# Start-up order of input loads and first normalised blocks, and the queue and semaphores for the last tile's output stores

A Trainium2 kernel in raw Bass for eight cores, reviewed for correctness before it was run.

## The reference

~~~python
import jax, jax.numpy as jnp
from jax import lax
import numpy as np
D_MODEL = 1024
BATCH = 4
SEQ = 8192
DEPTH = 2
CHUNK = 64
N_EVEN = (DEPTH + 1) // 2
N_ODD = DEPTH // 2
A_WIDTH = D_MODEL // 2
A_HEADS = 4
A_HEAD_DIM = A_WIDTH // A_HEADS
A_BLOCK = 128
B_WIDTH = D_MODEL // 2
POOL_WINDOWS = (2, 4, 8, 16)
B_GROUPS = len(POOL_WINDOWS)
B_GROUP_DIM = B_WIDTH // B_GROUPS
EVEN_IN = 2 * A_WIDTH + B_WIDTH
EVEN_MIX = A_WIDTH + B_WIDTH
C_WIDTH = D_MODEL // 2
C_KERNEL = 31
D_WIDTH = D_MODEL // 2
D_KERNEL = 3
ODD_IN = 2 * C_WIDTH + 3 * D_WIDTH
ODD_MIX = C_WIDTH + D_WIDTH
D_FF = -(-8 * D_MODEL // (3 * 256)) * 256
EPS = 1e-6
kernel_name = "hybrid_gmlp_pool_conformer_shortconv_trunk"
def rmsnorm(x, g):
    xf = x.astype(jnp.float32)
    y = xf * lax.rsqrt(jnp.mean(xf * xf, axis=-1, keepdims=True) + EPS)
    return (y * g.astype(jnp.float32)).astype(x.dtype)
def layernorm(x, g, b):
    xf = x.astype(jnp.float32)
    mu = jnp.mean(xf, axis=-1, keepdims=True)
    var = jnp.mean(jnp.square(xf - mu), axis=-1, keepdims=True)
    y = (xf - mu) * lax.rsqrt(var + EPS)
    return (y * g.astype(jnp.float32) + b.astype(jnp.float32)).astype(x.dtype)
def causal_depthwise_conv(x, w):
    k, c = w.shape
    return lax.conv_general_dilated(
        x, w[:, None, :].astype(x.dtype), window_strides=(1,), padding=[(k - 1, 0)],
        dimension_numbers=("NWC", "WIO", "NWC"), feature_group_count=c)
def mixer_a(u, v, w_s, b_s, ln_g, ln_b):
    bsz, s, _ = u.shape
    v = layernorm(v, ln_g, ln_b).reshape(bsz, s // A_BLOCK, A_BLOCK, A_HEADS, A_HEAD_DIM)
    pos = jnp.arange(A_BLOCK)
    mask = (pos[:, None] // CHUNK) >= (pos[None, :] // CHUNK)
    w = jnp.where(mask[None], w_s, jnp.zeros_like(w_s))
    sv = jnp.einsum("hij,bnjhd->bnihd", w, v) + b_s.T[None, None, :, :, None]
    return u * sv.reshape(bsz, s, A_WIDTH)
def mixer_b(x, w_pool, scale):
    bsz, s, _ = x.shape
    xf = x.astype(jnp.float32)
    csum = jnp.cumsum(xf, axis=1)
    t = jnp.arange(s)
    outs = []
    for gi, win in enumerate(POOL_WINDOWS):
        sl = slice(gi * B_GROUP_DIM, (gi + 1) * B_GROUP_DIM)
        cg = csum[..., sl]
        shifted = jnp.pad(cg, ((0, 0), (win, 0), (0, 0)))[:, :s]
        cnt = jnp.minimum(t + 1, win).astype(jnp.float32)[None, :, None]
        outs.append((cg - shifted) / cnt - xf[..., sl])
    pooled = jnp.stack(outs, axis=2).astype(x.dtype)
    y = jnp.einsum("bsgc,gcd->bsgd", pooled, w_pool).reshape(bsz, s, B_WIDTH)
    return y * scale
def mixer_c(a, g, w_dw, b_dw, ln_g, ln_b):
    h = a * jax.nn.sigmoid(g)
    h = causal_depthwise_conv(h, w_dw) + b_dw
    h = layernorm(h, ln_g, ln_b)
    return jax.nn.silu(h)
def mixer_d(bg, cg, xin, w_dw):
    return bg * causal_depthwise_conv(cg * xin, w_dw)
def swiglu(h, wg, wu, wd):
    return (jax.nn.silu(h @ wg) * (h @ wu)) @ wd
def setup_inputs(seed: int = 0) -> dict:
    key = jax.random.key(seed)
    ks = jax.random.split(key, 24)
    f = jnp.float32
    def nrm(k, shape, fan_in):
        return jax.random.normal(k, shape, f) * (fan_in ** -0.5)
    def gain(k, shape):
        return jnp.ones(shape, f) + 0.02 * jax.random.normal(k, shape, f)
    def small(k, shape):
        return 0.02 * jax.random.normal(k, shape, f)
    return {
        "x": jax.random.normal(ks[0], (BATCH, SEQ, D_MODEL), f),
        "even_w_in": nrm(ks[1], (N_EVEN, D_MODEL, EVEN_IN), D_MODEL),
        "even_w_out": nrm(ks[2], (N_EVEN, EVEN_MIX, D_MODEL), EVEN_MIX),
        "a_w_s": nrm(ks[3], (N_EVEN, A_HEADS, A_BLOCK, A_BLOCK), A_BLOCK),
        "a_b_s": gain(ks[4], (N_EVEN, A_HEADS, A_BLOCK)),
        "a_ln_g": gain(ks[5], (N_EVEN, A_WIDTH)),
        "a_ln_b": small(ks[6], (N_EVEN, A_WIDTH)),
        "b_w_pool": nrm(ks[7], (N_EVEN, B_GROUPS, B_GROUP_DIM, B_GROUP_DIM), B_GROUP_DIM),
        "b_scale": gain(ks[8], (N_EVEN, B_WIDTH)),
        "odd_w_in": nrm(ks[9], (N_ODD, D_MODEL, ODD_IN), D_MODEL),
        "odd_w_out": nrm(ks[10], (N_ODD, ODD_MIX, D_MODEL), ODD_MIX),
        "c_w_dw": nrm(ks[11], (N_ODD, C_KERNEL, C_WIDTH), C_KERNEL),
        "c_b_dw": small(ks[12], (N_ODD, C_WIDTH)),
        "c_ln_g": gain(ks[13], (N_ODD, C_WIDTH)),
        "c_ln_b": small(ks[14], (N_ODD, C_WIDTH)),
        "d_w_dw": nrm(ks[15], (N_ODD, D_KERNEL, D_WIDTH), D_KERNEL),
        "norm_mix_g": gain(ks[16], (DEPTH, D_MODEL)),
        "norm_ffn_g": gain(ks[17], (DEPTH, D_MODEL)),
        "ffn_w_gate": nrm(ks[18], (DEPTH, D_MODEL, D_FF), D_MODEL),
        "ffn_w_up": nrm(ks[19], (DEPTH, D_MODEL, D_FF), D_MODEL),
        "ffn_w_down": nrm(ks[20], (DEPTH, D_FF, D_MODEL), D_FF),
        "final_norm_g": gain(ks[21], (D_MODEL,)),
    }
def reference(x, even_w_in, even_w_out, a_w_s, a_b_s, a_ln_g, a_ln_b, b_w_pool, b_scale,
              odd_w_in, odd_w_out, c_w_dw, c_b_dw, c_ln_g, c_ln_b, d_w_dw,
              norm_mix_g, norm_ffn_g, ffn_w_gate, ffn_w_up, ffn_w_down, final_norm_g):
    h = x
    for layer in range(DEPTH):
        hn = rmsnorm(h, norm_mix_g[layer])
        if layer % 2 == 0:
            e = layer // 2
            z = hn @ even_w_in[e]
            za = jax.nn.gelu(z[..., :2 * A_WIDTH])
            u, v = za[..., :A_WIDTH], za[..., A_WIDTH:]
            zb = z[..., 2 * A_WIDTH:]
            ya = mixer_a(u, v, a_w_s[e], a_b_s[e], a_ln_g[e], a_ln_b[e])
            yb = mixer_b(zb, b_w_pool[e], b_scale[e])
            h = h + jnp.concatenate([ya, yb], axis=-1) @ even_w_out[e]
        else:
            o = layer // 2
            z = hn @ odd_w_in[o]
            ca = z[..., :C_WIDTH]
            cgt = z[..., C_WIDTH:2 * C_WIDTH]
            off = 2 * C_WIDTH
            dbg = z[..., off:off + D_WIDTH]
            dcg = z[..., off + D_WIDTH:off + 2 * D_WIDTH]
            dxin = z[..., off + 2 * D_WIDTH:]
            yc = mixer_c(ca, cgt, c_w_dw[o], c_b_dw[o], c_ln_g[o], c_ln_b[o])
            yd = mixer_d(dbg, dcg, dxin, d_w_dw[o])
            h = h + jnp.concatenate([yc, yd], axis=-1) @ odd_w_out[o]
        h = h + swiglu(rmsnorm(h, norm_ffn_g[layer]), ffn_w_gate[layer], ffn_w_up[layer],
                       ffn_w_down[layer])
    return rmsnorm(h, final_norm_g)
~~~

## The kernel before

This version passed the check below.

Parts that the change does not touch are left out, as marked.

~~~python
import numpy as np
from contextlib import ExitStack
import concourse.bass as bass
import concourse.mybir as mybir
from concourse.bass_utils import run_bass_kernel_spmd
F32 = mybir.dt.float32
BF16 = mybir.dt.bfloat16
AF = mybir.ActivationFunctionType
ALU = mybir.AluOpType
NCORES = 8
BATCH = 4
SEQ = 8192
D = 1024
DFF = 2816
KC = D // 128
FC = DFF // 128
T = 512
EPS = 1e-6
POOL_WINDOWS = (2, 4, 8, 16)
CK = 31
DK = 3
SLOT = 4096
NSLOT = 5
W = T + 32
JOINT = 0
KPARTS = ((0, 8), (8, 15), (15, 22))
# ... lines 27 to 36 left out
UNITS = _weight_units()
UNIT_AT = {u: i for i, u in enumerate(UNITS)}
class Op:
    __slots__ = ("eng", "fn", "is_dma", "dsem", "dcount", "deps", "signal", "sigidx", "idx", "rawwait")
class Prog:
    ENG = ("pe", "act", "dve", "pool", "sp")
# ... lines 43 to 48 left out
    def _add(self, eng, fn, reads, writes, is_dma=False, dsem=None):
# ... lines 50 to 56 left out
        if is_dma:
            self.dma_tot[dsem] = self.dma_tot.get(dsem, 0) + 16
            op.dcount = self.dma_tot[dsem]
        deps = {}
# ... lines 61 to 66 left out
        for k in rd:
            w = self.last_w.get(k)
            if w is not None:
                deps[w.idx] = ("raw", w)
        for k in wr:
            w = self.last_w.get(k)
            if w is not None and w.idx not in deps:
                deps[w.idx] = ("raw" if (isinstance(k, tuple) and k[0] == "ps") else "waw", w)
            for r in self.readers.get(k, ()):
                if r.idx not in deps:
                    deps[r.idx] = ("war", r)
# ... lines 78 to 89 left out
    def dve(self, fn, reads=(), writes=()):
        return self._add("dve", fn, reads, writes)
    def pool(self, fn, reads=(), writes=()):
        return self._add("pool", fn, reads, writes)
    def dma(self, eng, fn, dsem, reads=(), writes=()):
        return self._add(eng, fn, reads, writes, is_dma=True, dsem=dsem)
    def raw_wait(self, eng, dsem, value):
        op = self._add(eng, None, (), ())
        op.rawwait = (dsem, value)
        return op
    def finalize(self):
# ... lines 101 to 124 left out
        self.need = need
    def emit(self, eng_name, eng, esem, dsems, final_waits=()):
        waited = {}
        for op, lst in zip(self.ops, self.need):
# ... lines 129 to 131 left out
            for d in lst:
# ... lines 133 to 135 left out
                else:
                    key = ("e", d.eng)
                    val = d.sigidx
                if val > req.get(key, 0):
                    req[key] = val
            for key, val in req.items():
                if waited.get(key, 0) >= val:
                    continue
                waited[key] = val
                sem = dsems[key[1]] if key[0] == "d" else esem[key[1]]
                eng.wait_ge(sem, val)
            if op.rawwait is not None:
                eng.wait_ge(dsems[op.rawwait[0]], op.rawwait[1])
                continue
            ins = op.fn(eng)
            if op.is_dma:
                ins.then_inc(dsems[op.dsem], 16)
            elif op.signal:
                ins.then_inc(esem[op.eng], 1)
        for key, val in final_waits:
            sem = dsems[key[1]] if key[0] == "d" else esem[key[1]]
            eng.wait_ge(sem, val)
def build_nc(tpc):
# ... lines 159 to 173 left out
def _build(tpc, order, seen):
    assert tpc % T == 0
    NT = tpc // T
    NBLK = T // 128
    nrows = 128 + tpc
    nc = bass.Bass("TRN2", target_bir_lowering=False)
    def din(name, shape, dt=F32):
        return nc.dram_tensor(name, list(shape), dt, kind="ExternalInput")
# ... lines 182 to 187 left out
    bsbc_d = din("bsbc", [128, 512])
    wpool_d = din("wpool", [128, 512])
    pgen_d = din("pgen", [128, 512])
    pfirst_d = din("pfirst", [128, 512])
    pprev_d = din("pprev", [128, 64])
    cw_d = din("cw", [128, 4 * CK])
    dw_d = din("dw", [128, 4 * DK])
    cvec_d = din("cvec", [128, 12])
    ident_d = din("ident", [128, 128])
    out_d = nc.dram_tensor("out", [tpc, D], F32, kind="ExternalOutput")
    P = Prog()
    es = ExitStack()
    def sb(name, shape, dt):
        return es.enter_context(nc.sbuf_tensor("sb_" + name, list(shape), dt))
    ident = sb("ident", [128, 128], BF16)
    ones = sb("ones", [128, 128], BF16)
    small = sb("small", [128, 4], F32)
    wsT = sb("wsTb", [128, 4, 128], BF16)
    avec = sb("avec", [128, 12], F32)
    Bc = sb("Bc", [128, 4, 128], F32)
    wpool = sb("wpoolb", [128, 4, 128], BF16)
    pgen = sb("pgenb", [128, 4, 128], BF16)
    pfirst = sb("pfirstb", [128, 4, 128], BF16)
    pprev = sb("pprevb", [128, 4, 16], BF16)
    cw = sb("cw", [128, 4 * CK], F32)
    dw = sb("dw", [128, 4 * DK], F32)
    cvec = sb("cvec", [128, 12], F32)
    hb = [sb(f"h{i}", [128, NBLK, D], F32) for i in range(3)]
    NHN = 4
    hA = sb("hA", [128, KC, W], BF16)
    hB = sb("hB", [128, KC, T], BF16)
    actT = sb("actT", [128, FC, W], BF16)
    mixE = sb("mixE", [128, KC, W], BF16)
    mixO = sb("mixO", [128, KC, T], BF16)
    hc = sb("hc", [128, 4, W], BF16)
    pb = sb("pb", [128, 2, W], BF16)
    hnt = [sb(f"hnt{i}", [128, D], BF16) for i in range(NHN)]
    hnt.append(pb[:].rearrange("p r w -> p (r w)")[:, 0:D])
    pcar = sb("pcar", [128, 4, 2], BF16)
    pooled = mixE[:, 4:8, :]
    zbt = [sb(f"zbt{i}", [128, 512], BF16) for i in range(3)]
    NF = 10
    Fall = sb("Fall", [128, NF, W], F32)
    Fp = [Fall[:, i, :] for i in range(NF)]
    acc = sb("acc", [128, 4, T], F32)
    gbuf = [sb(f"g{i}", [128, D], F32) for i in range(2)]
    stats = sb("stats", [128, 6 * 8], F32)
    mv = sb("mv", [128, 2 * 8], F32)
    rsd = sb("rsd", [128, 24], F32)
    wring = [sb(f"wr{i}", [128, SLOT], BF16) for i in range(NSLOT)]
    psb = [es.enter_context(nc.psum_tensor(f"ps{i}", [128, 512], F32)) for i in range(8)]
    bank_ctr = [0]
    held = set()
    def next_bank():
        while bank_ctr[0] % 8 in held:
            bank_ctr[0] += 1
        b = bank_ctr[0] % 8
        bank_ctr[0] += 1
        return b
    esem = {e: es.enter_context(nc.semaphore(f"sem_{e}")) for e in ("pe", "act", "dve", "pool")}
    dsem_names = ["c", "c2", "cc", "ci", "g0", "g1"] + [f"x{i}" for i in range(3 * NBLK)] + [f"ost{i}" for i in range(4)]
    dsem_names += [f"t{i}" for i in range(NHN)]
    dsem_names += [f"{k}{i}" for i in range(NSLOT) for k in ("w", "k", "l")]
    dsems = {n: es.enter_context(nc.semaphore(f"dsem_{n}")) for n in dsem_names}
    P.group_sems = {"c", "c2", "cc"}
    def kF(i):
        return ("F", i)
    def cload(dst_ap, src_ap, key, sem="c"):
        P.dma("sp", lambda e, d=dst_ap, s=src_ap: e.dma_start(out=d, in_=s), sem, writes=[key])
    def ccast(dst_ap, src_ap, key, sem="cc"):
        P.dma("pool", lambda e, d=dst_ap, s=src_ap: e.dma_start(out=d, in_=s), sem, writes=[key])
    def load_rows(dst, r0, n, keys):
        s = keys[0][1] * NBLK + keys[0][2]
        P.dma("sp", lambda e, d=dst, r=r0, n=n: e.dma_start(out=d, in_=x_d.ap()[r:r + n, :]), f"x{s}", writes=keys)
    def hkeys(buf, blk):
        return [("h", buf, blk, 0), ("h", buf, blk, 1)]
    def load_tile(t):
        for b in range(NBLK):
            load_rows(hb[t % 3][:, b, :], 128 + t * T + b * 128, 128, hkeys(t % 3, b))
    units = order["u"] if order is not None else []
    kept = {}
    unit_pos = [0]
    released = [0]
    issued = [0]
    uses = {}
    def unit_src(u):
        kind = u[0]
        if kind == "kn":
            return [(0, KC, u[4])]
        if kind == "gu":
            return [(0, KC, 256), (2048, KC, 256)]
        return [(0, u[4] - u[3], 512)]
    def issue_load(pos):
        if order is None or pos >= len(units):
            return
        u = units[pos]
        s = pos % NSLOT
        parts = unit_src(u)
        total = sum(k * n for _, k, n in parts)
        n_before = units[:pos].count(u)
        if u in kept and kept[u][1] <= n_before:
            P.dma("sp", lambda e, d=wring[s][:, 0:total], a=kept[u][0]: e.dma_start(out=d, in_=a.ap()), f"l{s}",
                  reads=[("kept", u)], writes=[("w", s, 0), ("w", s, 1)])
            return
        P.dma("pool", lambda e, d=wring[s][:, 0:total], a=w_d.ap()[UNIT_AT[u]][:, 0:total]: e.dma_start(out=d, in_=a),
              f"w{s}", writes=[("w", s, 0), ("w", s, 1)])
    hold = []
    def lookahead():
        while not hold and issued[0] < released[0] + NSLOT:
            issue_load(issued[0])
            issued[0] += 1
    def use(u):
        pos = unit_pos[0]
        unit_pos[0] += 1
        seen["u"].append(u)
        s = pos % NSLOT
        lookahead()
        parts = unit_src(u)
        nth = uses.get(u, 0)
        uses[u] = nth + 1
        if nth == _keep_use(u) and units.count(u) > nth + 1:
            total = sum(k * n for _, k, n in parts)
            kt = nc.dram_tensor(f"kept{len(kept)}", [128, total], BF16, kind="Internal")
            kept[u] = (kt, nth + 1)
            P.dma("sp", lambda e, d=kt, a=wring[s][:, 0:total]: e.dma_start(out=d.ap(), in_=a), f"k{s}",
                  reads=[("w", s, 0), ("w", s, 1)], writes=[("kept", u)])
        views = [wring[s][:, off:off + k * n].rearrange("p (k n) -> p k n", k=k) for off, k, n in parts]
# ... lines 315 to 322 left out
    def load_g(i):
        s = g_pos[0] % 2
        g_pos[0] += 1
        P.dma("sp", lambda e, s=s, i=i: e.dma_start(out=gbuf[s][:], in_=grow_d.ap()[i]), f"g{s}", writes=[("g", s)])
        return s
    gq = []
    def next_g(gi):
        flush_g()
        seen["g"].append(gi)
        if order is None:
            return 0
        i, s = gq.pop(0)
        assert i == gi, (i, gi)
        return s
# ... lines 337 to 350 left out
    def rstd_from(var_ap, np_, key, out_col):
        P.pool(lambda e: e.tensor_tensor(out=rsd[0:np_, out_col:out_col + 1], in0=var_ap, in1=small[0:np_, 0:1],
                                         op=ALU.add), reads=[key, "small"], writes=[("rsd", out_col)])
        P.pool(lambda e: e.tensor_tensor(out=rsd[0:np_, out_col:out_col + 1], in0=rsd[0:np_, out_col:out_col + 1],
                                         in1=small[0:np_, 1:2], op=ALU.pow),
               reads=[("rsd", out_col), "small"], writes=[("rsd", out_col)])
    def hnkeys(s):
        return [("hnt", s)] if s < NHN else [("pb", 0), ("pb", 1)]
    def norm_square(hap, keys, np_, slot=None):
        s = hn_ctr[0] % NHN if slot is None else slot
        r = rs_ctr[0] % 8
# ... lines 362 to 364 left out
        junk = hnt[s]
        P.act(lambda e: e.activation(out=junk[0:np_, :], in_=hap, func=AF.Square, scale=1.0 / 32,
                                     accum_out=rsd[0:np_, 8 + r:9 + r]),
              reads=keys, writes=hnkeys(s) + [("ss", r)])
        rstd_from(rsd[0:np_, 8 + r:9 + r], np_, ("ss", r), r)
        return s, r
    def norm_scale(hap, keys, np_, gs, s, r, dst=None, dkeys=None):
        P.dve(lambda e: e.scalar_tensor_tensor(out=dst if dst is not None else hnt[s][0:np_, :], in0=hap,
                                               scalar=rsd[0:np_, r:r + 1], in1=gbuf[gs][0:np_, :],
                                               op0=ALU.mult, op1=ALU.mult),
              reads=keys + [("rsd", r), ("g", gs)], writes=dkeys if dst is not None else hnkeys(s))
    def by_dma(t, gi):
        return (t >= 4 and gi < 2) or (t >= 3 and gi == 2) or (2 <= t < NT - 1 and gi == 3)
    def dma_transpose(s, dsts):
        (ap, c0, n, keys), = dsts
        P.dma("sp", lambda e: e.dma_start_transpose(out=ap, in_=hnt[s][0:128, :]), f"t{s}", reads=hnkeys(s), writes=keys)
    def norm_transpose(s, np_, dsts):
        bk = next_bank()
        pt = psb[bk][:].bitcast(BF16).rearrange("p (c t) -> p c t", c=KC)
        for c in range(KC):
            P.pe(lambda e, c=c: e.transpose(pt[:, c, 0:np_], hnt[s][0:np_, c * 128:(c + 1) * 128], ident[0:np_, 0:np_]),
                 reads=hnkeys(s) + ["ident"], writes=[("ps", bk)])
        for ap, c0, n, keys in dsts:
            P.act(lambda e, ap=ap, c0=c0, n=n: e.activation(out=ap, in_=pt[:, :, c0:c0 + n], func=AF.Copy),
                  reads=[("ps", bk)], writes=keys)
    def colsA(b):
# ... lines 391 to 407 left out
    def blocks_of(t):
        return (["halo"] if t == 0 else []) + list(range(NBLK))
    def emix(t):
        return mixO if t == 1 else mixE
# ... lines 412 to 419 left out
    def vn_of(t, b):
        if t > 1:
            return hnt[b][:, 0:512], [("hnt", b)]
        i = NBLK if b == "halo" else b
        if t == 0:
            blk, q = (2, i) if i < 4 else (3, 0)
            return hb[2][:, blk, q * 256:(q + 1) * 256].bitcast(BF16), [("h", 2, blk, q // 2)]
        return hc[:, b, 0:512], [("hc", b)]
    def act_home(t, fc):
        if t == 1 and fc < 4 * JOINT:
            q = fc % 4
            return hb[2][:, 2 + fc // 4, q * 256:(q + 1) * 256].bitcast(BF16), 0, [("h", 2, 2 + fc // 4, q // 2)]
        return actT[:, fc, :], (32 if t == 1 else 0), [("act", fc)]
    assert NT > 1
    HALO128 = hb[2][:, 0, :]
    HALO32 = hb[2][0:32, 1, :]
    def h_of(t, b):
        if b == "halo":
            return HALO32, hkeys(2, 1), 32
        return hb[t % 3][:, b, :], hkeys(t % 3, b), 128
    A_KEYS = [("A", b) for b in ["halo"] + list(range(NBLK))]
    B_KEYS = [("B", b) for b in range(NBLK)]
    def akeys(t):
        return A_KEYS if t == 0 else A_KEYS[1:]
    def norm_tasks(t, gi, gs=None):
        if gs is None:
            gs = next_g(gi)
        todo = []
        for b in (list(range(NBLK)) if gi == 3 else blocks_of(t)):
            hap, keys, np_ = h_of(t, b)
            if gi == 0 and b == "halo":
                hap, keys, np_ = HALO128, hkeys(2, 0), 128
            box = []
            slot = NHN if b == "halo" and gi > 0 else None
            def square(hap=hap, keys=keys, np_=np_, box=box, slot=slot):
                box.extend(norm_square(hap, keys, np_, slot))
            def scale(hap=hap, keys=keys, np_=np_, box=box):
                norm_scale(hap, keys, np_, gs, box[0], box[1])
            if gi == 3:
                dst = [(hB[:, :, b * 128:(b + 1) * 128], 0, np_, [("B", b)])]
# ... lines 460 to 468 left out
            if by_dma(t, gi):
                def scale(hap=hap, keys=keys, np_=np_, box=box, dst=dst):
                    norm_scale(hap, keys, np_, gs, box[0], box[1])
                    dma_transpose(box[0], dst)
                def trans():
                    pass
            todo.append((square, scale, trans))
        return todo
    def pipelined(todo, between=None):
        n = len(todo)
        for i in range(n + 2):
            if i < n:
                todo[i][0]()
            if 0 < i <= n:
                todo[i - 1][1]()
            if i > 1:
                todo[i - 2][2]()
                if between is not None:
                    between(i - 2)
    def split_norm(t, gi):
        todo = norm_tasks(t, gi)
        for k in range(2):
            for x in todo:
                x[k]()
        prefetch_g()
        return [x[2] for x in todo]
    def staged(todo):
        at = [0]
        def step():
            i = at[0]
            at[0] += 1
            for k in range(3):
                if 0 <= i - k < len(todo):
                    todo[i - k][k]()
        return step
    def proj_fm(view, wk, oc, rhs, rkeys, seg):
# ... lines 505 to 521 left out
    v_pend = []
    def even_v(t, b, view, wk):
        bk = e_tm(t, b, view, wk)
        i = st_ctr[0] % 8
# ... lines 526 to 539 left out
    def v_rest():
        while v_pend:
            v_pend.pop(0)()
    def even_u(t, view, wk):
        ua, uk = ugate(t)
# ... lines 545 to 593 left out
    def pool_rest():
        if pend:
            pooling(*pend.pop())
    def pool_map(t):
        mix = emix(t)
# ... lines 599 to 607 left out
    U_V, U_U, U_Z = (("kn", "in0", None, c, 512) for c in (512, 0, 1024))
    def in_even(ts, first=None):
        (view,), wk = use(U_V)
        for t in ts:
            if first is not None:
                first(t, view, wk)
            else:
                for b in blocks_of(t):
                    even_v(t, b, view, wk)
        v_rest()
        done()
# ... lines 619 to 650 left out
    def add_residual(t, b, half, bk, np_):
        hap, keys, _ = h_of(t, b)
        P.dve(lambda e: e.tensor_tensor(out=hap[:, half * 512:(half + 1) * 512], in0=psb[bk][0:np_, :],
                                        in1=hap[:, half * 512:(half + 1) * 512], op=ALU.add),
              reads=[("ps", bk), keys[half]], writes=[keys[half]])
    def out_block(t, b, half, view, wk, mix, cols, mkeys):
# ... lines 657 to 661 left out
    def out_odd(t, after=None):
        views = both_halves("out1")
        for b in range(NBLK):
            for half, (view, wk) in enumerate(views):
                out_block(t, b, half, view, wk, mixO, slice(b * 128, (b + 1) * 128), MO_KEYS)
# ... lines 667 to 709 left out
    def ffn_down(t, lead, half, mid=None, each=None):
        blocks = blocks_of(t) if lead == 0 else list(range(NBLK))
        def lhs(k, b):
            if lead == 0:
# ... lines 714 to 717 left out
        if each is not None:
            views = []
            for k0, k1 in KPARTS:
                (view,), wk = use(("down", lead, half, k0, k1))
                views += [(view[:, k - k0, :], wk) for k in range(k0, k1)]
            for b in blocks:
                bk = next_bank()
                np_ = 32 if b == "halo" else 128
                for k in range(FC):
                    ap, keys = lhs(k, b)
                    mm(psb[bk][0:np_, :], ap, views[k][0], k == 0, k == FC - 1, views[k][1] + keys, bk)
                add_residual(t, b, half, bk, np_)
                each(b)
            done(len(KPARTS))
            return
        bks = [next_bank() for _ in blocks]
        held.update(bks)
        for pi, (k0, k1) in enumerate(KPARTS):
            (view,), wk = use(("down", lead, half, k0, k1))
            for k in range(k0, k1):
                for b, bk in zip(blocks, bks):
                    np_ = 32 if b == "halo" else 128
                    ap, keys = lhs(k, b)
                    mm(psb[bk][0:np_, :], ap, view[:, k - k0, :], k == 0, k == FC - 1, wk + keys, bk)
            done()
            if mid is not None:
                mid(pi)
        held.difference_update(bks)
        for b, bk in zip(blocks, bks):
            add_residual(t, b, half, bk, 32 if b == "halo" else 128)
    bg = []
    def pump(n):
        for _ in range(n):
            if bg:
                bg.pop(0)()
    def in_odd(t, rate, late=()):
        late = list(late)
# ... lines 755 to 794 left out
        for c in range(4):
# ... lines 796 to 815 left out
                    op0=ALU.mult, op1=ALU.add),
                    reads=[("pb", r), "dw", kF(c)], writes=[kF(c)])
            P.act(lambda e, c=c, r=r: e.activation(out=pcar[:, c, :], in_=pb[:, r, T + 30:W], func=AF.Copy),
                  reads=[("pb", r)], writes=[("pcar", c)])
            pump(rate[1])
            if c > 1 and late:
                late.pop(0)()
        done(2)
        (v_b,), wb = use(("kn", "in1", None, 1024, 512))
        for c in range(4):
            bk, p = proj_fm(v_b, wb, c, hA, ak[-NBLK:], (32, W))
            P.dve(lambda e, p=p, c=c: e.tensor_tensor(out=mixO[:, 4 + c, :], in0=p, in1=Fp[c][:, 0:T], op=ALU.mult),
                  reads=[("ps", bk), kF(c)], writes=[("mO", 4 + c)])
            pump(rate[2])
            if late:
                late.pop(0)()
        done()
    def ln_copies():
        for c in range(4):
            P.act(lambda e, c=c: e.activation(out=hB[:, c, :], in_=acc[:, c, :], func=AF.Copy),
                  reads=[("acc", c)], writes=B_KEYS)
            P.act(lambda e, c=c: e.activation(out=hB[:, 4 + c, :], in_=acc[:, c, :], func=AF.Square),
                  reads=[("acc", c)], writes=B_KEYS)
    def ln_rest():
        b1 = next_bank()
        for c in range(4):
            mm(psb[b1][:], ones[:], hB[:, c, :], c == 0, c == 3, ["ones"] + B_KEYS, b1)
        b2 = next_bank()
        for c in range(4):
            mm(psb[b2][:], ones[:], hB[:, 4 + c, :], c == 0, c == 3, ["ones"] + B_KEYS, b2)
        mean, msq, var, rstd = (Fp[i][:, 0:T] for i in (4, 5, 6, 7))
        P.dve(lambda e: e.tensor_scalar(out=mean, in0=psb[b1][:], scalar1=1.0 / 512, scalar2=None, op0=ALU.mult),
              reads=[("ps", b1)], writes=[kF(4)])
        P.dve(lambda e: e.tensor_tensor(out=msq, in0=mean, in1=mean, op=ALU.mult), reads=[kF(4)], writes=[kF(5)])
        P.dve(lambda e: e.scalar_tensor_tensor(out=var, in0=psb[b2][:], scalar=1.0 / 512, in1=msq, op0=ALU.mult,
                                               op1=ALU.subtract),
              reads=[("ps", b2), kF(5)], writes=[kF(6)])
        P.act(lambda e: e.activation(out=msq, in_=var, func=AF.Sqrt, bias=small[:, 0:1]),
              reads=[kF(6), "small"], writes=[kF(5)])
        P.dve(lambda e: e.reciprocal(out=rstd, in_=msq), reads=[kF(5)], writes=[kF(7)])
        for c in range(4):
            t1 = c % 2
            ft = Fp[t1][:, 0:T]
            P.dve(lambda e, c=c, ft=ft: e.tensor_tensor(out=ft, in0=acc[:, c, :], in1=mean, op=ALU.subtract),
                  reads=[("acc", c), kF(4)], writes=[kF(t1)])
            P.dve(lambda e, ft=ft: e.tensor_tensor(out=ft, in0=ft, in1=rstd, op=ALU.mult),
                  reads=[kF(t1), kF(7)], writes=[kF(t1)])
            P.act(lambda e, c=c, ft=ft: e.activation(out=mixO[:, c, :], in_=ft, func=AF.Silu, scale=cvec[:, 4 + c:5 + c],
                                                     bias=cvec[:, 8 + c:9 + c]),
                  reads=[kF(t1), "cvec"], writes=[("mO", c)])
    ost_ctr = [0]
    def final_out(t, stages=None):
        gs = next_g(4)
        def one(b):
            hap, keys, _ = h_of(t, b)
            n, r = norm_square(hap, keys, 128)
            norm_scale(hap, keys, 128, gs, n, r, hap, keys)
            s = ost_ctr[0] % 4
            ost_ctr[0] += 1
            r0 = t * T + b * 128
            P.dma("pool", lambda e, hap=hap, r0=r0: e.dma_start(out=out_d.ap()[r0:r0 + 128, :], in_=hap), f"ost{s}",
                  reads=keys, writes=[("out", t, b)])
        if stages is not None:
            stages(one)
        else:
            for b in range(NBLK):
                one(b)
        prefetch_g()
    MO_KEYS = [("mO", c) for c in range(KC)]
    P.pool(lambda e: e.memset(small[:, 0:1], EPS), writes=["small"])
    P.pool(lambda e: e.memset(small[:, 1:2], -0.5), writes=["small"])
    P.dve(lambda e: e.memset(ones[:], 1.0), writes=["ones"])
    load_rows(HALO128, 0, 128, hkeys(2, 0))
    prefetch_g()
    flush_g()
    ccast(ident[:], ident_d.ap(), "ident", "ci")
    issue_load(0)
    issued[0] = 1
    load_rows(hb[0][:, 0, :], 128, 128, hkeys(0, 0))
    P.raw_wait("sp", "w0", 16)
    for b in range(1, NBLK):
        load_rows(hb[0][:, b, :], 128 + b * 128, 128, hkeys(0, b))
    hold.append(1)
    def start_next():
        for dst, src, key in ((wpool, wpool_d, "wpool"), (pgen, pgen_d, "pgen"), (pfirst, pfirst_d, "pfirst"),
                              (pprev, pprev_d, "pprev")):
            ccast(dst[:].rearrange("p g d -> p (g d)"), src.ap(), key)
        issue_load(1)
        issued[0] = 2
        cload(avec[:], avec_d.ap(), "avec")
        cload(Fp[8][:, 0:512], wsT_d.ap(), kF(8))
        cload(Fp[9][:, 0:128], maskT_d.ap(), kF(9))
        cload(Fp[7][:, 0:512], bsbc_d.ap(), kF(7))
        load_tile(1)
    def start_rest():
        hold.clear()
        lookahead()
        load_rows(HALO32, 96, 32, hkeys(2, 1))
        cload(cw[:], cw_d.ap(), "cw", "c2")
        cload(dw[:], dw_d.ap(), "dw", "c2")
        cload(cvec[:], cvec_d.ap(), "cvec", "c2")
        prefetch_g()
        flush_g()
    g0 = next_g(0)
    def prepare_spatial():
        onesf = Fp[6][:, 0:128]
        P.dve(lambda e: e.memset(onesf, 1.0), writes=[kF(6)])
        for h in range(4):
            P.dve(lambda e, h=h: e.tensor_tensor(out=Fp[8][:, h * 128:(h + 1) * 128], in0=Fp[8][:, h * 128:(h + 1) * 128],
                                                 in1=Fp[9][:, 0:128], op=ALU.mult),
                  reads=[kF(8), kF(9)], writes=[kF(8)])
        P.dve(lambda e: e.tensor_copy(out=wsT[:].rearrange("p g d -> p (g d)"), in_=Fp[8][:, 0:512]),
              reads=[kF(8)], writes=["wsT"])
        bkc = next_bank()
        P.pe(lambda e: e.matmul(psb[bkc][:], onesf, Fp[8][:, 0:512], start=True, stop=True),
             reads=[kF(6), kF(8)], writes=[("ps", bkc)])
        for h in range(4):
            P.dve(lambda e, h=h: e.scalar_tensor_tensor(out=Bc[:, h, :], in0=psb[bkc][:, h * 128:(h + 1) * 128],
                                                        scalar=avec[:, 4 + h:5 + h], in1=Fp[7][:, h * 128:(h + 1) * 128],
                                                        op0=ALU.mult, op1=ALU.add),
                  reads=[("ps", bkc), "avec", kF(7)], writes=["Bc"])
    def run(todo):
        while todo:
            todo.pop(0)()
    def first_v(t, view, wk):
        if t > 0:
            return
        blocks = [(0, b) for b in blocks_of(0)] + [(1, b) for b in blocks_of(1)]
        def between(i):
            if i == 0:
                start_next()
            if i == 4:
                start_rest()
            if i > 0:
                even_v(*blocks[i - 1], view, wk)
        pipelined(norm_tasks(0, 0, g0) + norm_tasks(1, 0, g0), between)
        even_v(*blocks[-1], view, wk)
    in_even([0, 1], first_v)
    prefetch_g()
    g1 = next_g(1)
    norm1 = {}
    step1 = {}
    def before_out(t):
        if t == 0:
            pool_map(0)
            pool_rest()
            pool_map(1)
        norm1[t] = norm_tasks(t, 1, g1)
        step1[t] = staged(norm1[t])
    pre = []
    def after_out(t, b):
        if t == 1 and b < 2:
            step1[0]()
        step1[t]()
    out_even([0, 1], before_out, after_out)
    step1[1]()
    prefetch_g()
    pre = [x[2] for x in norm1[1][3:]]
    def first_hook(t, fc):
        if t == 0 and pre and fc > 0:
            pre.pop(0)()
    ffn_up([0, 1], 0, range(JOINT), first_hook)
    ffn_up([0], 0, range(JOINT, 6), first_hook)
    ffn_down(0, 0, 0)
    tasks = norm_tasks(0, 2)
    step2 = staged(tasks)
    ffn_down(0, 0, 1, each=lambda b: step2())
    step2()
    prefetch_g()
    todo = [x[2] for x in tasks[4:]]
    def norm2_hook(t, fc):
        if todo:
            todo.pop(0)()
    ffn_up([1], 0, range(JOINT, JOINT + 1), norm2_hook)
    in_odd(0, (4, 4, 3))
    for i in range(NT):
        nxt = i + 1 < NT
        if nxt:
            ffn_up([i + 1], 0, range(6) if i else range(JOINT + 1, 6), hook=lambda t, fc: pump(3 if i else 5))
            pump(len(bg))
            ln_copies()
            ffn_down(i + 1, 0, 0)
            ln_rest()
            ffn_down(i + 1, 0, 1)
            todo = split_norm(i + 1, 2)
            def after_odd(b):
                if b < 3:
                    todo.pop(0)()
                if b == 2:
                    run(todo)
            out_odd(i, after_odd)
            if i + 2 < NT:
                load_tile(i + 2)
            in_odd(i + 1, (3, 1, 1), split_norm(i, 3))
        else:
            step3 = staged(norm_tasks(i, 3))
            out_odd(i, lambda b: step3())
            step3()
            prefetch_g()
        pre = []
        def hook(t, fc):
            pump(3 if i + 2 < NT else 4)
            if i + 1 == NT and fc == 3:
                final_out(i - 1)
            if i + 2 < NT and fc == 8:
                pre.extend(split_norm(i + 2, 0))
            if fc >= 16 and pre:
                pre.pop(0)()
        ffn_up([i], 1, hook=hook, split=None if nxt else step3)
        run(pre)
        if i + 2 < NT:
            in_even([i + 2])
            def mid(pi):
                if pi == 0:
                    pool_rest()
                    pool_map(i + 2)
            ffn_down(i, 1, 0, mid=mid)
            out_even([i + 2])
            todo = split_norm(i + 2, 1)
            def mid1(pi):
                if pi == 0:
                    todo.pop(0)()
                elif pi == 1:
                    run(todo)
            ffn_down(i, 1, 1, mid=mid1)
            final_out(i)
        elif nxt:
            ffn_down(i, 1, 0, mid=lambda pi: pump(len(bg)))
            ln_copies()
            ffn_down(i, 1, 1, mid=lambda pi: ln_rest() if pi == 0 else None)
        else:
            ffn_down(i, 1, 0)
            final_out(i, lambda each: ffn_down(i, 1, 1, each=each))
    P.finalize()
    finals = [(("d", f"ost{s}"), P.dma_tot.get(f"ost{s}", 0)) for s in range(4)]
    if order is None:
        es.close()
        return None
    with nc.Block() as block:
        @block.sync
        def _(e):
            P.emit("sp", e, esem, dsems)
        @block.tensor
        def _(e):
            P.emit("pe", e, esem, dsems)
        @block.scalar
        def _(e):
            P.emit("act", e, esem, dsems)
        @block.vector
        def _(e):
            P.emit("dve", e, esem, dsems)
        @block.gpsimd
        def _(e):
            P.emit("pool", e, esem, dsems, final_waits=finals)
    es.close()
    return nc
def _pool_mats(first):
    pc = np.zeros((128, 4, 128), np.float32)
    pp = np.zeros((128, 4, 128), np.float32)
    for g, win in enumerate(POOL_WINDOWS):
        for t in range(128):
            cnt = min(t + 1, win) if first else win
            for k in range(win):
                tp = t - k
                if tp >= 0:
                    pc[tp, g, t] += 1.0 / cnt
                elif not first:
                    pp[128 + tp, g, t] += 1.0 / cnt
            pc[t, g, t] -= 1.0
    return pc.reshape(128, 512), pp.reshape(128, 512)
_NC_CACHE = {}
def kernel(x, even_w_in, even_w_out, a_w_s, a_b_s, a_ln_g, a_ln_b, b_w_pool, b_scale,
           odd_w_in, odd_w_out, c_w_dw, c_b_dw, c_ln_g, c_ln_b, d_w_dw,
           norm_mix_g, norm_ffn_g, ffn_w_gate, ffn_w_up, ffn_w_down, final_norm_g):
    f = np.float32
    x = np.asarray(x, f)
    B, S, _ = x.shape
    cps = NCORES // B
    tpc = S // cps
    if tpc not in _NC_CACHE:
        _NC_CACHE[tpc] = build_nc(tpc)
    nc = _NC_CACHE[tpc]
    def chunkvec(v):
        return np.ascontiguousarray(np.asarray(v, f).reshape(-1, 128).T)
    gains = [norm_mix_g[0], norm_ffn_g[0], norm_mix_g[1], norm_ffn_g[1], final_norm_g]
    grow = np.ascontiguousarray(np.broadcast_to(np.stack([np.asarray(g, f) for g in gains])[:, None, :], (5, 128, D)))
    wsT = np.ascontiguousarray(np.transpose(np.asarray(a_w_s, f)[0], (2, 0, 1)).reshape(128, 512))
    pos = np.arange(128)
    mask = (pos[:, None] // 64) >= (pos[None, :] // 64)
    maskT = np.ascontiguousarray(mask.T.astype(f))
    bsbc = np.ascontiguousarray(np.broadcast_to(np.asarray(a_b_s, f)[0].reshape(1, 512), (128, 512)))
    avec = np.ascontiguousarray(np.concatenate([chunkvec(np.asarray(a_ln_g, f)[0]), chunkvec(np.asarray(a_ln_b, f)[0]),
                                                chunkvec(np.asarray(b_scale, f)[0])], axis=1))
    wpool = np.ascontiguousarray(np.transpose(np.asarray(b_w_pool, f)[0], (1, 0, 2)).reshape(128, 512))
    pgen, pprev = _pool_mats(False)
    pprev = np.ascontiguousarray(pprev.reshape(128, 4, 128)[:, :, 0:16].reshape(128, 64))
    pfirst_seq, _ = _pool_mats(True)
    cw = np.ascontiguousarray(np.transpose(np.asarray(c_w_dw, f)[0].reshape(CK, 4, 128), (2, 1, 0)).reshape(128, 4 * CK))
    dw = np.ascontiguousarray(np.transpose(np.asarray(d_w_dw, f)[0].reshape(DK, 4, 128), (2, 1, 0)).reshape(128, 4 * DK))
    cvec = np.concatenate([chunkvec(np.asarray(c_b_dw, f)[0]), chunkvec(np.asarray(c_ln_g, f)[0]),
                           chunkvec(np.asarray(c_ln_b, f)[0])], axis=1)
    ident = np.eye(128, dtype=f)
# ... lines 1118 to 1160 left out
~~~

## The change

The change shortens the two ends of the kernel. At the start, all four blocks of tile 0 are loaded at once, the wait on the first weight load moves to just before the constants and tile 1, and the halo block runs through its three norm stages alone before the pipelined loop begins. At the end, the last tile's output stores go out from the sync queue on semaphores of their own, `last0` to `last3`. The sync engine waits for those four before it finishes.

~~~diff
--- before.py
+++ after.py
@@ -244,9 +244,9 @@
         b = bank_ctr[0] % 8
         bank_ctr[0] += 1
         return b
     esem = {e: es.enter_context(nc.semaphore(f"sem_{e}")) for e in ("pe", "act", "dve", "pool")}
-    dsem_names = ["c", "c2", "cc", "ci", "g0", "g1"] + [f"x{i}" for i in range(3 * NBLK)] + [f"ost{i}" for i in range(4)]
+    dsem_names = ["c", "c2", "cc", "ci", "g0", "g1"] + [f"x{i}" for i in range(3 * NBLK)] + [f"{k}{i}" for i in range(4) for k in ("ost", "last")]
     dsem_names += [f"t{i}" for i in range(NHN)]
     dsem_names += [f"{k}{i}" for i in range(NSLOT) for k in ("w", "k", "l")]
     dsems = {n: es.enter_context(nc.semaphore(f"dsem_{n}")) for n in dsem_names}
     P.group_sems = {"c", "c2", "cc"}
@@ -872,9 +872,11 @@
             norm_scale(hap, keys, 128, gs, n, r, hap, keys)
             s = ost_ctr[0] % 4
             ost_ctr[0] += 1
             r0 = t * T + b * 128
-            P.dma("pool", lambda e, hap=hap, r0=r0: e.dma_start(out=out_d.ap()[r0:r0 + 128, :], in_=hap), f"ost{s}",
+            last = t == NT - 1
+            P.dma("sp" if last else "pool", lambda e, hap=hap, r0=r0: e.dma_start(out=out_d.ap()[r0:r0 + 128, :], in_=hap),
+                  f"{'last' if last else 'ost'}{s}",
                   reads=keys, writes=[("out", t, b)])
         if stages is not None:
             stages(one)
         else:
@@ -890,19 +892,17 @@
     flush_g()
     ccast(ident[:], ident_d.ap(), "ident", "ci")
     issue_load(0)
     issued[0] = 1
-    load_rows(hb[0][:, 0, :], 128, 128, hkeys(0, 0))
-    P.raw_wait("sp", "w0", 16)
-    for b in range(1, NBLK):
-        load_rows(hb[0][:, b, :], 128 + b * 128, 128, hkeys(0, b))
+    load_tile(0)
     hold.append(1)
     def start_next():
         for dst, src, key in ((wpool, wpool_d, "wpool"), (pgen, pgen_d, "pgen"), (pfirst, pfirst_d, "pfirst"),
                               (pprev, pprev_d, "pprev")):
             ccast(dst[:].rearrange("p g d -> p (g d)"), src.ap(), key)
         issue_load(1)
         issued[0] = 2
+        P.raw_wait("sp", "w0", 16)
         cload(avec[:], avec_d.ap(), "avec")
         cload(Fp[8][:, 0:512], wsT_d.ap(), kF(8))
         cload(Fp[9][:, 0:128], maskT_d.ap(), kF(9))
         cload(Fp[7][:, 0:512], bsbc_d.ap(), kF(7))
@@ -943,13 +943,15 @@
         blocks = [(0, b) for b in blocks_of(0)] + [(1, b) for b in blocks_of(1)]
         def between(i):
             if i == 0:
                 start_next()
-            if i == 4:
+            if i == 3:
                 start_rest()
-            if i > 0:
-                even_v(*blocks[i - 1], view, wk)
-        pipelined(norm_tasks(0, 0, g0) + norm_tasks(1, 0, g0), between)
+            even_v(*blocks[i], view, wk)
+        todo = norm_tasks(0, 0, g0) + norm_tasks(1, 0, g0)
+        for stage in todo.pop(0):
+            stage()
+        pipelined(todo, between)
         even_v(*blocks[-1], view, wk)
     in_even([0, 1], first_v)
     prefetch_g()
     g1 = next_g(1)
@@ -1047,15 +1049,16 @@
             ffn_down(i, 1, 0)
             final_out(i, lambda each: ffn_down(i, 1, 1, each=each))
     P.finalize()
     finals = [(("d", f"ost{s}"), P.dma_tot.get(f"ost{s}", 0)) for s in range(4)]
+    lasts = [(("d", f"last{s}"), P.dma_tot.get(f"last{s}", 0)) for s in range(4)]
     if order is None:
         es.close()
         return None
     with nc.Block() as block:
         @block.sync
         def _(e):
-            P.emit("sp", e, esem, dsems)
+            P.emit("sp", e, esem, dsems, final_waits=lasts)
         @block.tensor
         def _(e):
             P.emit("pe", e, esem, dsems)
         @block.scalar
~~~

## The check

The check is the build for the chip, then a run in the instruction-level simulator with its race detector on. The run must end, and the outputs must be finite and agree with the reference within bounds. The ways it can end:

A. it passes
B. a data race: two accesses to the same memory (SBUF, PSUM or DRAM) that nothing orders, a PSUM bank conflict among them
C. a semaphore race: a wait that different increments can meet, or an increment or clear that is not ordered with a wait and can change what the wait sees
D. deadlock or hang: instructions wait on each other for ever, whether the build finds the cycle, the simulator stops, or the run times out
E. NaN or inf turns up in an output or on the way
F. wrong values: finite, but they differ from the reference by more than the check allows
G. a read of memory that was never written or still holds another tile's data, or an access out of bounds
H. the build refuses the kernel: no space, an operand or instruction that the hardware rules do not allow, or a check of the builder such as low-precision accumulation
I. the chip stops the program with an error

## The review, before the run

**Output stores of the last tile.** `last = t == NT - 1` is true only for `final_out(i, lambda each: ...)` in the final branch. Tile NT-2 is stored from the `fc == 3` hook and stays on the pool queue.
- With tpc 4096, NT is 8 and `ost_ctr` is 28 on entry. The last four stores therefore take s = 0, 1, 2, 3, and each `last{s}` gets exactly one increment of 16.
- `lasts` reads `dma_tot` after every op was added, so SP waits for 16 on each. The pool's `finals` drop to 7 × 16 = 112 per `ost{s}`, taken from the same counter. No store is left without a wait at the end.
- The data is ordered through `reads=keys`. `norm_scale` on DVE writes `hap` in place, and the SP DMA waits on the DVE semaphore. No later load writes that `h` buffer.
- The store is fp32 to fp32. The Trainium skill's page "DMA: Bandwidth & Descriptors" keeps casts for GpSimd and allows plain copies from SP, so SP may issue it.
- SP runs in order, so a store that waits on DVE could block weight reloads behind it. In the `each` path all three `use(("down", ...))` calls come before the block loop, and no unit follows. Tracked dependencies point only to earlier ops, so no cycle forms.
- Names and space: the comprehension creates all of `ost0..3` and `last0..3`. The total is 49 semaphores with the four engine ones, against the 256 on the core, of which some are reserved.

**Moved wait.** `P.raw_wait("sp", "w0", 16)` is the place that deserves the least trust, because the dependency tracker does not see it.
- Liveness: `issue_load(0)` is on the pool queue before any norm op. Only two memsets and the `ident` cast precede it, and none of them waits for SP. The 16 always arrives.
- A second `w0` increment comes from position 5 at the earliest, since `NSLOT` is 5. That load waits for every PE read of slot 0, including `even_v(1, 3)`.
- `even_v(1, b)` needs tile 1's rows, and `load_tile(1)` follows the wait on SP. The second increment is thus ordered after the wait, so it is not ambiguous.
- The old position only shared out bandwidth. Nothing took data ordering from it.

**`load_tile(0)`.** It gives rows `128 + 0*T + b*128`, buffer `hb[0]`, keys `hkeys(0, b)` and semaphores `x0..x3`, the same as the removed loop.

**Pipeline indices.** Nine tasks: halo, then four blocks each of tiles 0 and 1.
- Task 0 is popped and its square, scale and transpose run in order. Eight tasks remain, so `between(i)` runs for i = 0..7 after the transpose of task i+1.
- `even_v(*blocks[i])` covers 0..7 and the trailing call covers 8. Each block is projected once and after its own transpose.
- The PE and bank order is tr0, tr1, v0, tr2, v1, ..., exactly as before. Bank rotation and the `hn_ctr`, `rs_ctr` and `st_ctr` sequences do not change.
- `start_rest` at i == 3 falls after square 6, scale 5 and transpose 4, the same point as the old i == 4. The HALO32 load, `prefetch_g` and `hold.clear()` keep their order.
- `start_next` now follows square 3, scale 2 and transpose 1, but still precedes `even_v` of block 0. The loads into `Fp[7..9]`, the `c` and `cc` groups and `issue_load(1)` still precede all their users. The second `use` comes after `first_v` returns.

**Slot reuse.** Square 4 reuses `hnt[0]` after transpose 0, and the `("hnt", s)` keys track it. The halo takes slot 0 here, because the `pb` slot is only for `gi > 0`.

**First pass, order None.** `issue_load` returns early and `raw_wait` is added but never emitted, as before. The order in `seen` is unchanged.

**Numerics.** Operands and arithmetic are the same. No new memory is read, and no shape changes.

The remaining doubt lies in parts left out, such as the body of `_add` and `finalize`, which handle semaphore names generically in what is shown.

A 93%, B 2%, C 2%, D 1%, E 0%, F 1%, G 0%, H 1%, I 0%

Forecast: A

## The result

The version passed the check. It also gave the right result on a Trainium2 chip.

## Which parts matter

Each of these was run through the same check:

- the change without its part at lines 876 to 876 (from `P.dma("pool", lambda e, hap=hap, r0=r0: e.dma_start(out=out_d.ap()[r0:`) of the kernel before: passed the check
- the change without its part at lines 1051 to 1057 (from `if order is None:`) of the kernel before: failed with a semaphore race ("SemaphoreRace: The program ends on core 0 but no engine of the core is ordered after these semaphore increments. Wait for each on core 0 before the program ends (a plain Pool drain also waits for Pool's own DMAs): /   semaphore $123 dsem_last0: SP (I-1356) (incremented it to 16) /   semaphore $125 dsem_last1: SP (I-1358) (incremented it to 16)")

## Why

The riskiest place at the end of the kernel is the move of the last tile's stores from the pool queue to SP. `last = t == NT - 1` sends them to `last{s}`, so the pool's `finals`, which name only `ost{s}`, no longer cover them.

- What covers them is `P.emit("sp", e, esem, dsems, final_waits=lasts)`. The sequence is 4096 rows per core and T is 512, so NT is 8.
- `ost_ctr` is 28 when the last tile begins, and each `last{s}` gets one increment of 16. `P.dma_tot.get(f"last{s}", 0)` gives the same 16, so SP waits for exactly that.
- The run without the part at lines 1051 to 1057 decides this point. It failed with "SemaphoreRace: The program ends on core 0 but no engine of the core is ordered after these semaphore increments". The message names `dsem_last0` and `dsem_last1` at 16. Some engine must therefore wait for these increments before the program ends, and here SP does.
- The run without the part at line 876 keeps all stores on the pool queue, and it passed. The `last` totals are then 0 by the same `get`, and the pool's `finals` cover all stores again. For this check the move is thus optional, but once it is made a final wait for the new semaphores must come with it.

The stored data is ordered by `reads=keys`. `norm_scale` writes `hap` on DVE under the same keys, so the SP store waits for DVE. Without those keys the store could read rows that are not yet scaled (not run).

At the start, the hand-placed wait is `P.raw_wait("sp", "w0", 16)`.

- It cannot hang. In code order `issue_load(0)` stands on the pool queue first, behind only two memsets and the `ident` cast. The wait on SP comes later, and nothing the pool needs for that load lies behind it.
- A second `w0` increment needs slot 0 again, which is position 5 at the earliest because NSLOT is 5. That load waits for the PE reads of slot 0, `even_v(1, b)` among them.
- Those reads need tile 1's rows, and `load_tile(1)` follows the wait on SP. Placed after `load_tile(1)`, the wait would lose this chain (not run).

The loop indices were shifted together. Popping the halo task leaves eight tasks, so `between` runs for i = 0 to 7. Each call follows the transpose of task i + 1.

- `even_v(*blocks[i], view, wk)` covers blocks 0 to 7, and the trailing call covers block 8. Had the old guarded `blocks[i - 1]` stayed, block 7 would never be projected (not run).
- `if i == 3: start_rest()` falls after transpose 4, where the old `i == 4` fell.
- `start_next` now comes one step later, yet `load_tile(1)` is still traced before the first square of tile 1. If it came after that square, the tracker would put the read before the load (not run).

`load_tile(0)` issues the same rows, keys and semaphores `x0` to `x3` as the removed lines.

The evidence does not settle some points. No run without the start-up parts is shown, so their safety rests on reading and on the pass of the whole. No run shows whether the stores needed semaphores of their own rather than `ost{s}`. No timing is shown, so any gain in speed is open.

## On a chip

One correct run on a Trainium2 chip is shown, but a simulator pass, and one chip run too, leaves open other timings of the DMA engines, for instance how the store queues interleave. The Trainium skill's page "DMA: Bandwidth & Descriptors" says that completion is not FIFO per issuing engine and that only the full count of 16 means all data has landed; the code waits for that full count on each `last{s}`. The runs shown measure no speed.

## The review in hindsight

The forecast was right. The step that decided it was the count "each `last{s}` gets exactly one increment of 16", joined to "SP waits for 16 on each" and "No store is left without a wait at the end". The run without lines 1051 to 1057 confirms that this wait carries the pass.

The index check also held: "Each block is projected once and after its own transpose" agrees with the eight calls of `between` and the trailing call.

One small point is the ranking. The review gave the least trust to the moved `raw_wait`, while the only failure shown came from leaving out the final wait. It proved that wait present but did not say that dropping it would be a semaphore race. The doubt about the `raw_wait` was reasonable all the same, since no data dependency orders that wait, and it was closed by the chain through `load_tile(1)`.

## What to carry to other kernels

When a DMA moves to another queue or semaphore near the end of a kernel, check that some engine still waits for its full count before the program ends; here the run without that wait failed with a semaphore race. Work the final count out from the number of DMAs on each semaphore, and check that the old queue's final wait shrank by the same stores. When one task is pulled out ahead of a pipelined loop, recount every index that the loop's callback uses.
